# A change to a kernel

A Trainium2 kernel in Tile. Each change is traced through the code before it is run; then its result is given, and at the end why.

## The inputs

From the reference program:

~~~python
D_MODEL = 1024
BATCH = 1
SEQ = 512
DEPTH = 2
N_MIXERS = 2
N_RWKV_LAYERS = (DEPTH + 1) // 2
N_GMLP_LAYERS = DEPTH // 2
N_MEM = 256
RWKV_HEAD = 64
RWKV_HEADS = D_MODEL // RWKV_HEAD
LORA_DECAY = 64
LORA_AAA = 64
LORA_GATE = 160
GN_EPS = 64e-5
GMLP_CHUNK = 128
GMLP_WIDTH = 2 * D_MODEL
GMLP_GROUP_DIM = 128
GMLP_GROUPS = GMLP_WIDTH // GMLP_GROUP_DIM
XATTN_HEADS = 4
XATTN_HEAD_DIM = D_MODEL // XATTN_HEADS
D_FF = 2816
RMS_EPS = 1e-6
kernel_name = "rwkv7_gmlp_interleaved_macaron_memxattn"
~~~

The reference program's inputs, by name, type and shape:

~~~text
x: float32 [1, 512, 1024]
mem: float32 [1, 256, 1024]
mem_norm: float32 [1024]
mem_w_kv: float32 [1024, 2048]
ffn1_norm: float32 [2, 1024]
ffn1_w_in: float32 [2, 1024, 5632]
ffn1_w_out: float32 [2, 2816, 1024]
mix_norm: float32 [2, 1024]
xattn_norm: float32 [2, 1024]
xattn_wq: float32 [2, 1024, 1024]
xattn_wo: float32 [2, 1024, 1024]
ffn2_norm: float32 [2, 1024]
ffn2_w_in: float32 [2, 1024, 5632]
ffn2_w_out: float32 [2, 2816, 1024]
rwkv_mu: float32 [1, 6, 1024]
rwkv_w_rkv: float32 [1, 1024, 3072]
rwkv_w0: float32 [1, 1024]
rwkv_w1: float32 [1, 1024, 64]
rwkv_w2: float32 [1, 64, 1024]
rwkv_a0: float32 [1, 1024]
rwkv_a1: float32 [1, 1024, 64]
rwkv_a2: float32 [1, 64, 1024]
rwkv_g1: float32 [1, 1024, 160]
rwkv_g2: float32 [1, 160, 1024]
rwkv_k_k: float32 [1, 1024]
rwkv_k_a: float32 [1, 1024]
rwkv_r_k: float32 [1, 16, 64]
rwkv_ln_w: float32 [1, 1024]
rwkv_ln_b: float32 [1, 1024]
rwkv_w_o: float32 [1, 1024, 1024]
gmlp_w_uv: float32 [1, 1024, 4096]
gmlp_v_norm: float32 [1, 2048]
gmlp_w_s: float32 [1, 16, 128, 128]
gmlp_b_s: float32 [1, 16, 128]
gmlp_w_o: float32 [1, 2048, 1024]
final_norm: float32 [1024]
~~~

## The kernel

This version passes the check below. Parts that the changes do not touch are left out, as marked.

~~~python
import math
from contextlib import ExitStack
import numpy as np
import concourse.bass as bass
import concourse.tile as tile
from concourse import mybir
F32 = mybir.dt.float32
F32R = mybir.dt.float32r
AF = mybir.ActivationFunctionType
ALU = mybir.AluOpType
PSUM = bass.MemoryType.PSUM
DRAM = bass.MemoryType.DRAM
P = 128
C = 1024
T = 512
NT = T // P
KC = C // P
NF = 22
NMEM = 256
N_L1 = KC * 288
HID = 2048
CH = 64
NCH = T // CH
RMS_EPS = 1e-6
GN_EPS = 64e-5
DECAY = math.exp(-0.5)
MU, W0, A0, KK, KA, RK, VN = 0, 6, 7, 8, 9, 10, 11
NCOL = 13
I_ID, I_MA, I_M32, I_IND, I_SEL = 0, 128, 256, 288, 512
NCON = 640
FFN_GROUPS = (range(0, 6), range(6, 14), range(14, 22))
class Trunk:
    def __init__(self, ctx, tc, ins, out, plan):
# ... lines 34 to 38 left out
        self.const = ctx.enter_context(tc.tile_pool(name="const", bufs=1))
        self.dram = ctx.enter_context(tc.tile_pool(name="dram", bufs=1, space=DRAM))
        self.small = ctx.enter_context(tc.tile_pool(name="small", bufs=2))
        self.con = self.const.tile([P, NCON], F32, name="con")
        nc.sync.dma_start(self.con, ins["consts"])
        self.cols = self.const.tile([P, NCOL, KC], F32, name="cols")
        nc.sync.dma_start(self.cols, ins["cols"])
        self.mhalf = self.const.tile([P, 32], F32, name="mhalf")
        nc.gpsimd.memset(self.mhalf, -0.5)
        self.ident = self.con[:, I_ID : I_ID + P]
        self.kv_scr = [self.dram.tile([P, 1024], F32, name=f"kv_scr{h}") for h in range(4)]
        self.m_scr = self.dram.tile([2, P, 1024], F32, name="m_scr")
        self.mem_todo = True
        self.x_scr = self.dram.tile([NT, P, C], F32, name="x_scr")
    def pool(self, stack, name, bufs, side=None, space=None):
        kw = dict(name=name, bufs=bufs, reuse_waits="tile")
        if side:
            kw["side"] = side
        if space:
            kw["space"] = space
        return stack.enter_context(self.tc.tile_pool(**kw))
    def open_w(self, stack, raw, split):
        self.wraw = self.pool(stack, "wraw", raw)
        self.wspl = self.pool(stack, "wspl", split)
    def open_main(self, stack):
        self.psp = self.pool(stack, "psp", 8, space=PSUM)
        self.open_w(stack, 3, 5)
        self.xp = self.pool(stack, "xp", 1)
        self.actp = self.pool(stack, "actp", 2)
        self.t2 = self.pool(stack, "t2", 2)
        self.tA = self.pool(stack, "tA", 2)
        self.gp = self.pool(stack, "gp", 1)
    def psum(self):
        return self.psp.tile([P, 512], F32, tag="ps", name="ps")
    def act_tile(self, name):
        hi = self.actp.tile([P, KC, T], F32R, tag="a_hi", name=name + "_hi")
        lo = self.actp.tile([P, KC, T], F32R, tag="a_lo", name=name + "_lo")
        return hi, lo
    def split(self, hi, lo, src, eng=None):
        self.nc.scalar.copy(hi, src)
        for i in range(0, hi.shape[-1], 512) if eng is self.nc.gpsimd else ():
            s = slice(i, i + 512)
            eng.tensor_tensor(lo[:, s], src[:, s], hi[:, s].bitcast(F32), ALU.subtract)
        if eng is not self.nc.gpsimd:
            self.nc.vector.tensor_tensor(lo, src, hi.bitcast(F32), ALU.subtract)
    def wload(self, src, n=1024, eng=None):
        raw = self.wraw.tile([P, n], F32, tag="raw", name="wraw")
        self.nc.sync.dma_start(raw, src)
        hi = self.wspl.tile([P, n], F32R, tag="whi", name="whi")
        lo = self.wspl.tile([P, n], F32R, tag="wlo", name="wlo")
        self.split(hi, lo, raw, eng)
        return hi, lo
    def mm3(self, ps, l, r, start, stop):
        mm = self.nc.tensor.matmul
        mm(ps, l[0], r[0], start=start, stop=False)
        mm(ps, l[0], r[1], start=False, stop=False)
        mm(ps, l[1], r[0], start=False, stop=stop)
    def gemm_a(self, ps, w, act, n0=0, n1=T, nk=KC):
        for k in range(nk):
            self.mm3(
                ps[:, n0:n1],
                [q[:, k * P : (k + 1) * P] for q in w],
                [q[:, k, n0:n1] for q in act],
                k == 0,
                k == nk - 1,
            )
    def gemm_b(self, act, src, nch, evac, nt=NT, nbs=2, stag=0, lead=0, first=None):
        nk = 2 * nch
        for nb in range(nbs):
            ps = [self.psum() for _ in range(nt)]
            st = stag if nb == nbs - 1 else nch if lead and nb == 0 else 0
            def step(t, ch, w):
                for a in range(2):
                    k = 2 * ch + a
                    self.mm3(
                        ps[t],
                        [q[:, k, t * P : (t + 1) * P] for q in act],
                        [q[:, a * 512 : (a + 1) * 512] for q in w],
                        k == 0,
                        k == nk - 1,
                    )
# ... lines 120 to 132 left out
    def bcast_row(self, pool, row, n, tag):
        t = pool.tile([P, n], F32, tag=tag, name=tag)
        self.nc.scalar.dma_start(t, row.partition_broadcast(P))
        return t
    def sumsq(self, src, n, eps, prev=None):
        nc = self.nc
        for i in range(0, src.shape[-1], 512):
            junk = self.t2.tile([P, 512], F32, tag="t2b", name="junk")
            ss = self.small.tile([P, 1], F32, tag="ss", bufs=4, name="ss")
            nc.scalar.activation(junk, src[:, i : i + 512], AF.Square, accum_out=ss)
            ms = self.small.tile([P, 1], F32, tag="ms", bufs=8, name="ms")
            nc.vector.tensor_scalar(ms, ss, 1.0 / n, eps if prev is None else prev, ALU.mult, ALU.add)
            prev = ms
        return prev
    def rsqrt(self, ms):
        rs = self.small.tile([P, 1], F32, tag="rs", bufs=4, name="rs")
        self.nc.gpsimd.tensor_tensor(rs, ms, self.mhalf[:, 0:1], ALU.pow)
        return rs
    def rstd(self, src, n, eps):
        return self.rsqrt(self.sumsq(src, n, eps))
    def norm_t(self, src, gain, dst, ms=None, xn=None):
        nc = self.nc
        ms = self.sumsq(src, C, RMS_EPS) if ms is None else self.sumsq(src[:, 512:], C, RMS_EPS, ms)
        rs = self.rsqrt(ms)
        xn = self.tA.tile([P, 1024], F32, tag="xn", name="xn") if xn is None else xn
# ... lines 158 to 160 left out
        def transposes():
            for h in range(2):
                ps = self.psum()
                for j in range(4):
                    k = 4 * h + j
                    nc.tensor.transpose(ps[:, j * P : (j + 1) * P], xn[:, k * P : (k + 1) * P], self.ident)
                dst(h, ps.rearrange("p (k t) -> p k t", k=4))
        return transposes
    def norm_into(self, act, t, src, gain, ms=None):
        def dst(h, ps):
            sl = (slice(None), slice(4 * h, 4 * h + 4), slice(t * P, (t + 1) * P))
            self.split(act[0][sl], act[1][sl], ps)
        return self.norm_t(src, gain, dst, ms)
    def load_x(self, src):
        self.x = self.xp.tile([P, NT, C], F32, tag="x", name="x")
        for t in range(NT):
            self.nc.sync.dma_start(self.x[:, t, :], src[t])
    def begin(self, i):
# ... lines 179 to 185 left out
        if kind == "rwkv":
            self.hT = self.r1.tile([P, KC, T + 1], F32, tag="h", name="hT")
            self.nc.gpsimd.memset(self.hT[:, :, 0:1], 0.0)
            self.pre = self.r1.tile([P, N_L1 + 2 * C], F32, tag="L", name="pre")
            self.nc.scalar.dma_start(self.pre[:, :N_L1], self.ins["lora_1"])
        else:
            self.nT = self.act_tile("nT")
    def norm_next(self, i, t, ms=None):
# ... lines 194 to 196 left out
        if kind == "final":
            ms = self.sumsq(src, C, RMS_EPS) if ms is None else self.sumsq(src[:, 512:], C, RMS_EPS, ms)
            rs = self.rsqrt(ms)
            y = self.tA.tile([P, 1024], F32, tag="xn", name="y")
# ... lines 201 to 205 left out
        elif kind == "rwkv":
            nc.sync.dma_start(self.x_scr[t], src)
            def dst(h, ps):
                nc.scalar.copy(self.hT[:, 4 * h : 4 * h + 4, 1 + t * P : 1 + (t + 1) * P], ps)
            o = N_L1 + (t % 2) * C
            return self.norm_t(src, self.gain, dst, ms, self.pre[:, o : o + C])
        else:
            return self.norm_into(self.nT, t, src, self.gain, ms)
    def add_x(self, scale, final, nxt):
        def evac(t, nb, ps):
            xs = self.x[:, t, nb * 512 : (nb + 1) * 512]
            if scale == 1.0:
                self.nc.vector.tensor_tensor(xs, ps, xs, ALU.add)
            else:
                self.nc.vector.scalar_tensor_tensor(xs, ps, scale, xs, ALU.mult, ALU.add)
            if final and nb == 0:
                if t == 0:
                    self.begin(nxt)
                mss[t] = self.sumsq(xs, C, RMS_EPS)
            if final and nb == 1:
                self.defer.append(self.norm_next(nxt, t, mss[t]))
        mss = {}
        return evac
    def flush(self, n=None):
        for _ in range(len(self.defer) if n is None else n):
            self.defer.pop(0)()
    def ffn(self, l, which, nxt):
# ... lines 233 to 236 left out
        def finish(hT, j, pg, pu):
            s = self.t2.tile([P, T], F32, tag="t2a", name="silu")
            nc.scalar.activation(s, pg, AF.Silu)
            h = self.t2.tile([P, T], F32, tag="t2b", name="h")
            nc.vector.tensor_tensor(h, pu, s, ALU.mult)
            self.split(hT[0][:, j, :], hT[1][:, j, :], h)
        for gi, fs in enumerate(FFN_GROUPS):
# ... lines 244 to 269 left out
            self.gemm_b(
# ... lines 271 to 273 left out
                self.add_x(0.5, last, nxt),
                stag=len(fs) // 2 if last else 0,
            )
    def mem_prep(self):
        nc = self.nc
        self.mem_todo = False
        gain = self.tA.tile([P, C], F32, tag="xn", name="mgain")
        nc.scalar.dma_start(gain, self.ins["mem_norm"].partition_broadcast(P))
        for t in range(2):
            m = self.tA.tile([P, C], F32, tag="m", name="m")
            nc.scalar.dma_start(m, self.ins["mem"][t * P : (t + 1) * P, :])
            def dst(h, ps, t=t):
                o = self.t2.tile([P, 4, P], F32, tag="t2a", name="mo")
                nc.scalar.copy(o, ps)
                d = self.m_scr[h].rearrange("p (k t) -> p k t", k=4)
                nc.scalar.dma_start(d[:, :, t * P : (t + 1) * P], o)
            self.defer.append(self.norm_t(m, gain, dst, xn=m))
    def mem_load(self):
        mT = self.r1.tile([P, 2, KC, NMEM], F32R, tag="h", name="mT")
        for i in range(4):
            raw = self.wraw.tile([P, 512], F32, tag="raw", name="mraw")
            self.nc.sync.dma_start(raw, self.m_scr[i // 2][:, (i % 2) * 512 : (i % 2) * 512 + 512])
            self.split(*[mT[:, j, 2 * i : 2 * i + 2, :].rearrange("p k t -> p (k t)") for j in range(2)], raw)
        self.mT = mT[:, 0], mT[:, 1]
    def mem_k(self):
# ... lines 299 to 301 left out
        for i in range(2 * KC):
# ... lines 303 to 308 left out
            for k in range(4):
# ... lines 310 to 316 left out
                if k % 2 == 1:
                    yield
            if h == 1:
                o = self.mst.tile([P, NMEM], F32, tag="kst", name="kst")
                nc.scalar.copy(o, ps[:, :NMEM])
                nc.sync.dma_start(self.kv_scr[f // 2][:, (f % 2) * 256 : (f % 2) * 256 + 256], o)
    def mem_v(self):
# ... lines 324 to 326 left out
        for i in range(2 * KC):
# ... lines 328 to 333 left out
            for t in range(2):
                self.mm3(ps[t], [q[:, k, t * P : (t + 1) * P] for q in self.mT], w, k == 0, k == KC - 1)
                yield
            if k == KC - 1:
                for t in range(2):
                    for j in range(2):
                        o = self.mst.tile([P, 256], F32, tag="kst", name="vst")
                        nc.scalar.copy(o, ps[t][:, j * 256 : (j + 1) * 256])
                        nc.sync.dma_start(self.kv_scr[2 * nb + j][:, 512 + t * 256 : 768 + t * 256], o)
    def attn(self, l, nxt):
# ... lines 344 to 347 left out
        with ExitStack() as st:
# ... lines 349 to 364 left out
            def scores(h):
                kv[h] = self.wload(self.kv_scr[h])
                out = []
                for tp in range(2):
# ... lines 369 to 380 left out
                    mx = self.small.tile([P, 2], F32, tag="mx", name="mx")
                    nc.vector.tensor_reduce(mx, ps3, mybir.AxisListType.X, ALU.max)
                    nm = self.small.tile([P, 2], F32, tag="nm", name="nm")
                    nc.vector.tensor_scalar(nm, mx, -1.0 / 16.0, None, ALU.mult)
                    sm = self.small.tile([P, 2], F32, tag="sm", name="sm")
                    p = smp.tile([P, 2, NMEM], F32, tag="p", name="p")
# ... lines 387 to 395 left out
                    rc = self.small.tile([P, 2], F32, tag="rc", name="rc")
# ... lines 397 to 401 left out
            def values(h, p):
                ph = ptp.tile([P, 2, T], F32R, tag="ph", name="ph")
                pl = ptp.tile([P, 2, T], F32R, tag="pl", name="pl")
                for mc in range(2):
                    ps = self.psum()
                    for t in range(NT):
                        nc.tensor.transpose(
                            ps[:, t * P : (t + 1) * P], p[t // 2][:, t % 2, mc * P : (mc + 1) * P], self.ident
                        )
# ... lines 411 to 424 left out
            values(3, pend)
            self.gemm_b(oT, lambda nb, ch: wo[nb, ch], 4, self.add_x(1.0, True, nxt), stag=3)
    def gmlp(self, l, nxt):
        nc = self.nc
        ins = self.ins
        nT = self.nT
        with ExitStack() as st:
            vp = self.pool(st, "vp", 1)
            v = vp.tile([P, NT, HID], F32, name="v")
            ws = vp.tile([P, 16, P], F32, name="ws")
            bs = vp.tile([P, 16, P], F32, name="bs")
            nc.scalar.dma_start(ws, ins["gmlp_w_sT"])
            nc.scalar.dma_start(bs.rearrange("p g t -> p (g t)"), ins["gmlp_b_s"].partition_broadcast(P))
            nc.gpsimd.affine_select(
                ws, ws, pattern=[[0, 16], [1, P]], compare_op=ALU.is_ge, fill=0.0, base=0, channel_multiplier=-1
            )
            def evac_v(t, nb, ps):
                nc.scalar.activation(v[:, t, nb * 512 : (nb + 1) * 512], ps, AF.Gelu_apprx_tanh)
                if nb == 3:
                    rs = self.rstd(v[:, t, :], HID, RMS_EPS)
                    nc.vector.tensor_scalar(v[:, t, :], v[:, t, :], rs, None, ALU.mult)
            self.gemm_b(nT, lambda nb, ch: ins["gmlp_w_v"][nb, ch], 4, evac_v, nbs=4, lead=2)
            for half in range(2):
                us = self.act_tile("us")
                for j in range(8):
# ... lines 450 to 452 left out
                    u = self.t2.tile([P, T], F32, tag="t2a", name="u")
                    nc.scalar.activation(u, pu, AF.Gelu_apprx_tanh)
                    pv = self.psum()
                    for t in range(NT):
                        nc.tensor.matmul(
                            pv[:, t * P : (t + 1) * P],
                            v[:, t, g * P : (g + 1) * P],
                            ws[:, g, :],
                            start=True,
                            stop=True,
                        )
                    m = self.t2.tile([P, NT, P], F32, tag="t2b", name="m")
# ... lines 465 to 476 left out
                self.gemm_b(
# ... lines 478 to 480 left out
                    self.add_x(1.0, half == 1, nxt),
                    stag=4 if half == 1 else 0,
                )
    def rwkv(self, st):
        nc = self.nc
        r2 = self.pool(st, "r2", 1)
        self.AR = r2.tile([P, KC, NCH, P], F32, name="AR")
        self.BK = r2.tile([P, KC, NCH, P], F32, name="BK")
        self.D = r2.tile([P, KC, NCH], F32, name="D")
        self.bon = r2.tile([P, NT, 16], F32, name="bon")
        self.sg = r2.tile([P, T], F32, name="sg"), r2.tile([32, T], F32, name="sg2")
        self.TT = [r2.tile([P, 32, 64], F32, name="TT0"), None]
        self.ivp = self.pool(st, "ivp", 1)
        scp = self.pool(st, "scp", 2, side="right", space=PSUM)
        self.sc = lambda: scp.tile([P, 512], F32, tag="sc", name="sc")
# ... lines 496 to 499 left out
    def rwkv_in(self, st, prologue):
        nc, ins = self.nc, self.ins
        col = lambda i, ct: self.cols[:, i, ct : ct + 1]
        hT = self.hT
        AR, BK = self.AR, self.BK
        self.psp = self.pool(st, "psr", 5, space=PSUM)
        acc = self.pool(st, "acc", 1, space=PSUM)
        sc = self.sc
        tmps = ExitStack()
        tp = self.pool(tmps, "tp", 2)
        mm = nc.tensor.matmul
        act = nc.scalar.activation
        omu = self.const.tile([P, 6, KC], F32, name="omu")
        nc.vector.tensor_scalar(omu, self.cols[:, 0:6, :], -1.0, 1.0, ALU.mult, ALU.add)
        oka = self.const.tile([P, KC], F32, name="oka")
        nc.vector.tensor_scalar(oka, self.cols[:, KA, :], -1.0, 1.0, ALU.mult, ALU.add)
        nkk = self.const.tile([P, KC], F32, name="nkk")
        nc.vector.tensor_scalar(nkk, self.cols[:, KK, :], -1.0, None, ALU.mult)
        ind = self.const.tile([P, 224], F32R, name="ind")
        nc.vector.tensor_copy(ind, self.con[:, I_IND : I_IND + 224])
        sel = self.const.tile([P, P], F32R, name="sel")
        nc.vector.tensor_copy(sel, self.con[:, I_SEL : I_SEL + P])
        c3 = lambda ap: ap.rearrange("p (c t) -> p c t", c=NCH)
        halves = (slice(0, 64), slice(64, 128))
        def xmix(m, ct):
            t1 = tp.tile([P, T], F32, tag="xm1", name="xm1")
            act(t1, hT[:, ct, 0:T], AF.Identity, scale=col(MU + m, ct))
            xm = tp.tile([P, T], F32, tag="xm2", name="xm2")
            nc.vector.scalar_tensor_tensor(
                xm, hT[:, ct, 1 : T + 1], omu[:, m, ct : ct + 1], t1, ALU.mult, ALU.add
            )
            return xm
        ep_ = self.pool(tmps, "ep_", 1)
        def tmp(tag, dt=F32):
            return ep_.tile([P, T + 1], dt, tag=tag, name=tag, bufs=1 + (tag[0] == "s"))
        with ExitStack() as sl:
            lp = self.pool(sl, "lora", 1)
            lx = self.pool(sl, "lx", 6)
            scm, twa = tmp("fe")[:, :T], tmp("em")[:, :T]
            nc.gpsimd.memset(scm, 1.0)
            nc.gpsimd.memset(c3(scm)[:, :, 0:1], 0.0)
            w2 = lp.tile([P, C], F32, name="w2")
            nc.scalar.dma_start(w2, ins["lora_2"])
            w2s = [lp.tile([P, C], F32R, name=f"w2{i}") for i in range(2)]
            self.split(*w2s, w2)
            tws = [lp.tile([P, T], F32R, name=f"tw{i}") for i in range(2)]
            w1 = self.pre[:, :N_L1].rearrange("p (k m) -> p k m", k=KC)
            pwa, pg, pg2 = [self.psum() for _ in range(3)]
            for half in range(2):
                s = slice(256 * half, 256 * half + 256)
                for ct in range(KC):
                    f = dict(start=ct == 0, stop=ct == KC - 1)
                    h = hT[:, ct, 256 * half + 1 : 256 * half + 257]
                    dx = lx.tile([P, 256], F32, tag="dx", bufs=3, name="dx")
                    nc.gpsimd.tensor_tensor(dx, hT[:, ct, s], h, ALU.subtract)
                    xw, xa, xg = [lx.tile([P, 256], F32, tag="xm", name="xm") for _ in range(3)]
                    for m, z in ((1, xw), (4, xa), (5, xg)):
                        nc.vector.scalar_tensor_tensor(z, dx, col(MU + m, ct), h, ALU.mult, ALU.add)
                    mm(pwa[0:64, s], w1[:, ct, 0:64], xw, **f)
                    mm(pwa[64:128, s], w1[:, ct, 64:128], xa, **f)
                    mm(pg[0:64, s], w1[:, ct, 128:192], xg, **f)
                    mm(pg[64:128, s], w1[:, ct, 192:256], xg, **f)
                    mm(pg2[0:32, s], w1[:, ct, 256:288], xg, **f)
                self.flush()
            act(twa[0:64], pwa[0:64, :], AF.Tanh)
            nc.vector.tensor_copy(twa[64:128], pwa[64:128, :])
            self.split(*tws, twa)
            sg, sg2 = self.sg
            act(sg, pg, AF.Sigmoid)
            act(sg2, pg2[:32, :], AF.Sigmoid)
            L = self.r1.tile([P, KC, T], F32, tag="L", name="L")
            for ct in range(KC):
                cs = slice(ct * P, ct * P + P)
                ps = self.psum()
                self.mm3(ps, [z[0:64, cs] for z in w2s], [z[0:64] for z in tws], True, True)
                s = lx.tile([P, T], F32, tag="s", bufs=2, name="s")
                act(s, ps, AF.Sigmoid, bias=col(W0, ct))
                nc.vector.tensor_tensor_scan(L[:, ct, :], scm, s, 0.0, ALU.mult, ALU.add)
                ps = self.psum()
                self.mm3(ps, [z[64:128, cs] for z in w2s], [z[64:128] for z in tws], True, True)
                act(AR[:, ct, :, 64:128], c3(ps), AF.Sigmoid, bias=col(A0, ct))
            act(self.D, L.rearrange("p k (c t) -> p k c t", c=NCH)[:, :, :, CH - 1], AF.Exp, scale=-DECAY)
        xsp = self.pool(st, "xsp", 8, side="right")
        queue, inv = [], [self.inverse(0), self.inverse(1)]
        now = [0]
        ready, ahead = [False, False], list(range(8))
        def pump(n=1):
            for _ in range(n):
                while queue:
                    if next(queue[0], 1) is None:
                        break
                    queue.pop(0)
            if inv[0] is not None:
                if ready[0] and now[0] >= 0 and next(inv[0], 1) is not None:
                    inv[0] = None
            elif inv[1] is not None and ready[1] and (ahead or self.ttp):
                ahead[:1] = []
                if next(inv[1], 1) is not None:
                    inv[1] = None
        def headsums(ps, parts, eng):
            vs, hs = {}, {}
            for i in range(6):
                if i < 4:
                    vs[i] = parts(i)
                if 0 <= i - 2 < 4:
                    l = ind[:, 32 * (5 - i) : 32 * (5 - i) + P]
                    for j, z in enumerate(hs.pop(i - 2)):
                        mm(ps, l, z, start=i == 2 and j == 0, stop=i == 5 and j == 1)
                if 0 <= i - 1 < 4:
                    hs[i - 1] = tmp("sh", F32R)[:, :T], tmp("sl", F32R)[:, :T]
                    self.split(*hs[i - 1], vs.pop(i - 1), eng)
                yield
        def post_k(nb):
            pn = acc.tile([P, 512], F32, tag="acc", name="pn")
            def part(i):
                ct = 4 * nb + i
                raw, a = AR[:, ct, :, 0:64], AR[:, ct, :, 64:128]
                sq = tmp("sq")[:, :T]
                act(c3(sq), raw, AF.Square, scale=col(KK, ct))
                fe, em = tmp("fe")[:, :T], tmp("em")[:, :T]
                act(em, L[:, ct, :], AF.Exp, scale=DECAY)
                act(c3(fe), a, AF.Identity, scale=col(KA, ct), bias=oka[:, ct : ct + 1])
                nc.vector.tensor_tensor(fe, fe, em, ALU.mult)
                nc.gpsimd.tensor_tensor(a, a, c3(em), ALU.mult)
                for par, rows in enumerate(halves):
                    ko = 64 - 64 * par
                    eng = nc.gpsimd if par else nc.vector
                    eng.tensor_tensor(BK[rows, ct, :, ko : ko + 64], raw[rows], c3(fe[rows]), ALU.mult)
                return sq
            yield from headsums(pn, part, nc.vector)
            n1 = tmp("sq")[:, :T]
            nc.vector.tensor_scalar(n1, pn, 1e-24, None, ALU.max)
            n2 = tmp("fe")[:, :T]
            nc.vector.transpose(n2, n1)
            n3 = tmp("em")[:, :T]
            nc.gpsimd.memset(n3, 0.0)
            b3 = lambda ap: ap.rearrange("p (b h) -> p b h", b=16)[:, :, 0:2]
            yield
            act(b3(n2), b3(n2), AF.Sqrt)
            nc.vector.reciprocal(b3(n3), b3(n2))
            yield
            n4 = tmp("sq")[:, :T]
            nc.vector.transpose(n4, n3)
            ih = tmp("sh", F32R)[:, :T]
            il = tmp("sl", F32R)[:, :T]
            self.split(ih, il, n4)
            yield
            yield
            for i in range(4):
                ct = 4 * nb + i
                rs = slice(32 * i, 32 * i + 32)
                ps = sc()
                mm(ps, sel[rs], ih[rs], start=True, stop=False)
                mm(ps, sel[rs], il[rs], start=False, stop=True)
                ep = tmp("em")
                act(ep[:, 1:], L[:, ct, :], AF.Exp, scale=-DECAY)
                nc.gpsimd.memset(c3(ep[:, 0:T])[:, :, 0:1], 1.0)
                kn = tmp("fe")[:, :T]
                raw, a = AR[:, ct, :, 0:64], AR[:, ct, :, 64:128]
                nc.vector.scalar_tensor_tensor(c3(kn), raw, nkk[:, ct : ct + 1], c3(ps), ALU.mult, ALU.mult)
                nc.gpsimd.tensor_tensor(raw, c3(kn), c3(ep[:, 0:T]), ALU.mult)
                for par, rows in enumerate(halves):
                    bo = 64 * par
                    nc.vector.scalar_tensor_tensor(
                        BK[rows, ct, :, bo : bo + 64], a[rows], -1.0, c3(kn[rows]), ALU.mult, ALU.mult
                    )
                yield
            ready[nb] = True
        def post_r(nb):
            pb = acc.tile([P, 512], F32, tag="acc", name="pb")
            def part(i):
                ct = 4 * nb + i
                ep = tmp("em")[:, :T]
                act(ep, L[:, ct, :], AF.Exp, scale=-DECAY)
                r = AR[:, ct, :, 64:128]
                nc.vector.tensor_tensor(r, r, c3(ep), ALU.mult)
                q = tmp("sq")[:, :T]
                for par, rows in enumerate(halves):
                    ko = 64 - 64 * par
                    nc.vector.scalar_tensor_tensor(
                        c3(q[rows]),
                        r[rows],
                        self.cols[rows, RK, ct : ct + 1],
                        BK[rows, ct, :, ko : ko + 64],
                        ALU.mult,
                        ALU.mult,
                    )
                return q
            yield from headsums(pb, part, nc.gpsimd)
            bs = tmp("sq")[:, :T]
            nc.vector.tensor_copy(bs, pb)
            yield
            ps = sc()
            for t in range(NT):
                nc.tensor.transpose(ps[:, t * P : (t + 1) * P], bs[:, t * P : (t + 1) * P], self.ident)
            nc.vector.tensor_copy(
                self.bon[:, :, 8 * nb : 8 * nb + 8].rearrange("p t (i h) -> p t i h", i=4),
                ps.rearrange("p (t i h) -> p t i h", t=NT, i=4)[:, :, :, 0:2],
            )
        def evac_k(nb, f, ps):
            nc.scalar.copy(AR[:, 4 * nb + f, :, 0:64], c3(ps))
            if f == 3:
                queue.append(post_k(nb))
        def evac_r(nb, f, ps):
            if f == 0:
                while not ready[nb]:
                    pump()
            nc.scalar.copy(AR[:, 4 * nb + f, :, 64:128], c3(ps))
            if f == 3:
                queue.append(post_r(nb))
        def evac_v(nb, t, ps):
            if nb == 0 and t == 0:
                while queue:
                    pump()
                tmps.close()
                self.v = self.r1.tile([P, NT, C], F32, tag="L", name="v")
            nc.scalar.copy(self.v[:, t, nb * 512 : (nb + 1) * 512], ps)
            if nb == 0 and t == 3:
                queue.append(prologue())
        projs = ((2, 1, evac_k), (0, 0, evac_r), (3, 2, evac_v))
        steps = [(p, nb, k) for p in range(3) for nb in range(2) for k in range(KC)]
        xs, ws = {}, {}
        def prepare(i):
            if i >= len(steps):
                return
            p, nb, k = steps[i]
            m, wi, _ = projs[p]
            ws[i] = self.wload(ins["rwkv_w_rkv"][wi, nb, k // 2][:, (k % 2) * 512 : (k % 2) * 512 + 512], 512, nc.gpsimd if p == 2 or (p == 1 and k % 9 == 1) else nc.vector)
            if nb == 0:
                xm = xmix(m, k)
                xh = xsp.tile([P, 2, T], F32R, tag="xs", name="xs")
                nc.scalar.copy(xh[:, 0], xm)
                nc.gpsimd.tensor_tensor(xh[:, 1], xm, xh[:, 0].bitcast(F32), ALU.subtract)
                xs[p, k] = xh[:, 0], xh[:, 1]
        prepare(0)
        prepare(1)
        for i, (p, nb, k) in enumerate(steps):
            if k == 0:
                ps = [self.psum() for _ in range(4)]
            x, w = xs[p, k], ws.pop(i)
            for f in range(4):
                fs = slice(f * P, (f + 1) * P)
                if p == 2:
                    self.mm3(ps[f], [z[:, fs] for z in x], w, k == 0, k == KC - 1)
                else:
                    self.mm3(ps[f], [z[:, fs] for z in w], x, k == 0, k == KC - 1)
            prepare(i + 2)
            now[0] = i
            pump()
            pump()
            if k == KC - 1:
                for f in range(4):
                    projs[p][2](nb, f, ps[f])
        while queue or inv[0] is not None:
            pump()
        return inv[1] or iter(())
    def inverse(self, q):
        nc = self.nc
        AR, BK, ivp = self.AR, self.BK, self.ivp
        sc = lambda: self.sc()
        rows = (slice(0, 64), slice(64, 128))
        m32 = self.con[:, I_M32 : I_M32 + 32]
        MD = ivp.tile([P, 32, 32], F32, tag="MD", name="MD")
        LT = ivp.tile([P, 32, 32], F32, tag="LT", name="LT")
        for k in range(4):
            ct = 4 * q + k
            ps = sc().rearrange("p (h t) -> p h t", h=8)
            for c in range(NCH):
                for par in range(2):
                    r0 = 64 * par
                    nc.tensor.matmul(
                        ps[r0 : r0 + 32, c, :],
                        BK[rows[par], ct, c, r0 : r0 + 32],
                        AR[rows[par], ct, c, 0:64],
                        start=True,
                        stop=True,
                    )
                    nc.tensor.matmul(
                        ps[r0 + 32 : r0 + 64, c, 0:32],
                        BK[rows[par], ct, c, r0 + 32 : r0 + 64],
                        AR[rows[par], ct, c, 32:64],
                        start=True,
                        stop=True,
                    )
            hs = slice(8 * k, 8 * k + 8)
            nc.vector.tensor_tensor(
                MD[:, hs, :], ps[:, :, 0:32], m32.unsqueeze(1).to_broadcast([P, 8, 32]), ALU.mult
            )
            for r0 in (0, 64):
                nc.scalar.copy(LT[r0 : r0 + 32, hs, :], ps[r0 : r0 + 32, :, 32:64])
            yield
        M2 = ivp.tile([P, 32, 32], F32, tag="M2", name="M2")
        nc.vector.transpose(M2, MD.rearrange("p h t -> p t h"))
        X = ivp.tile([P, 32, 32], F32, tag="X", name="X")
        nc.gpsimd.memset(X, 0.0)
        nc.gpsimd.memset(X.rearrange("p t s -> p (t s)")[:, 0:1024:33], 1.0)
        nc.vector.tensor_copy(X[:, 1:32, 0:1], M2[:, 1:32, 0:1])
        work = 0
        for s in range(1, 31):
            n = 31 - s
            tmp = ivp.tile([P, 256], F32, tag="tmp", name="tmp")
            tv = tmp[:, : n * (s + 1)].rearrange("p (t j) -> p t j", t=n)
            nc.vector.tensor_tensor(
                tv,
                M2[:, s + 1 : 32, s : s + 1].to_broadcast([P, n, s + 1]),
                X[:, s : s + 1, 0 : s + 1].to_broadcast([P, n, s + 1]),
                ALU.mult,
            )
            xs = X[:, s + 1 : 32, 0 : s + 1]
            nc.vector.tensor_tensor(xs, xs, tv, ALU.add)
            work += n * (s + 1) + 64
            if work > 380:
                work = 0
                yield
        if self.TT[q] is None:
            self.TT[q] = self.ttp.tile([P, 32, 64], F32, name="TT1")
        TT = self.TT[q]
        A2 = ivp.tile([P, 32, 32], F32, tag="MD", name="A2")
        H = ivp.tile([P, 32, 32], F32, tag="M2", name="H")
        nc.vector.transpose(A2.rearrange("p h s -> p s h"), X.rearrange("p t s -> p s t"))
        yield
        XT = ivp.tile([P, 32, 32], F32, tag="M2", name="XT")
        nc.vector.transpose(XT.rearrange("p h t -> p t h"), X)
        yield
        for r0 in (0, 64):
            r1 = r0 + 32
            nc.scalar.copy(TT[r0 : r0 + 32, :, 0:32], XT[r0 : r0 + 32])
            nc.scalar.copy(TT[r1 : r1 + 32, :, 32:64], XT[r1 : r1 + 32])
            nc.gpsimd.memset(TT[r1 : r1 + 32, :, 0:32], 0.0)
        yield
        for step in range(2):
            for b in range(4):
                ps = sc().rearrange("p (h t) -> p h t", h=16)
                hs = slice(8 * b, 8 * b + 8)
                for h in range(8 * b, 8 * b + 8):
                    for r0 in (0, 64):
                        r1 = r0 + 32
                        if step == 0:
                            o, l, r = ps[r1 : r1 + 32, h % 8, :], LT[r0:r1, h, :], A2[r0:r1, h, :]
                        else:
                            o, l, r = ps[r0:r1, h % 8, :], H[r1 : r1 + 32, h, :], TT[r1 : r1 + 32, h, 32:64]
                        nc.tensor.matmul(o, l, r, start=True, stop=True)
                for r0 in (0, 64):
                    r1 = r0 + 32
                    if step == 0:
                        nc.scalar.copy(H[r1 : r1 + 32, hs, :], ps[r1 : r1 + 32, 0:8])
                    else:
                        nc.scalar.copy(TT[r0:r1, hs, 32:64], ps[r0:r1, 0:8])
                yield
    def rwkv_scan(self, st):
        nc, ins = self.nc, self.ins
        AR, BK, D = self.AR, self.BK, self.D
        sg, sg2 = self.sg
        sc = self.sc
        rows = (slice(0, 64), slice(64, 128))
        mm = nc.tensor.matmul
        cof = lambda q: slice(4 * q, 4 * q + 4)
        def load_par(q):
            p4 = c1.tile([P, 4, 512], F32, tag="par", name="par")
            hs = slice(512 * q, 512 * q + 512)
            for i, k in enumerate(("rwkv_ln_w", "rwkv_ln_b")):
                nc.scalar.dma_start(p4[:, i], ins[k][hs].partition_broadcast(P))
            nc.scalar.dma_start(p4[:, 2], ins["rwkv_g2"][0:P, hs])
            nc.scalar.dma_start(p4[:32, 3], ins["rwkv_g2"][P:160, hs])
            return p4
        def load_v(n):
            q, c = divmod(n, NCH)
            t, tr = c // 2, slice((c % 2) * 64, (c % 2) * 64 + 64)
            SV = cps[n % 2].tile([P, 2, 4, 64], F32, tag="SV", name="SV")
            AV = cps[n % 2].tile([P, 2, 4, 64], F32, tag="AV", name="AV")
            vv = self.v[tr, t, 512 * q : 512 * q + 512].rearrange("p (k a i) -> p a k i", k=4, a=2)
            for par in range(2):
                nc.sync.dma_start(SV[rows[1 - par], par], vv[:, par])
                nc.sync.dma_start(AV[rows[1 - par], par], vv[:, par])
                if c == 0:
                    nc.gpsimd.memset(SV[rows[par], par], 0.0)
            return SV, AV
        def new_m(n):
            return cps[n % 2].tile([P, 2, 4, P], F32, tag="M", name="M")
        def score(n, M, par):
            q, c = divmod(n, NCH)
            ps = sc().rearrange("p (k j) -> p k j", k=4)
            for i in range(4):
                ct = 4 * q + i
                mm(ps[:, i], BK[rows[par], ct, c, :], AR[rows[par], ct, c, :], start=True, stop=True)
            mA = self.con[:, I_MA : I_MA + P].unsqueeze(1).to_broadcast([P, 4, P])
            nc.vector.tensor_tensor(M[:, par], ps, mA, ALU.mult)
            nc.scalar.copy(M[rows[par], par, :, 0:64], AR[rows[par], cof(q), c, 0:64])
            nc.scalar.copy(rz[n % 2][rows[par], par], AR[rows[par], cof(q), c, 64:128])
        def decayed(n):
            q, c = divmod(n, NCH)
            b = BK[:, cof(q), c, :]
            nc.gpsimd.tensor_tensor(b, b, D[:, cof(q), c : c + 1].to_broadcast([P, 4, P]), ALU.mult)
        def turned(n):
            q, c = divmod(n, NCH)
            ps = sc()
            for i in range(4):
                nc.tensor.transpose(ps[:, i * P : (i + 1) * P], BK[:, 4 * q + i, c, :], self.ident)
            BT = cps[n % 2].tile([P, 4, P], F32, tag="BT", name="BT")
            nc.scalar.copy(BT.rearrange("p k j -> p (k j)"), ps)
            return BT
        def gate(t, q, p4):
            lnw, lnb, g2a, g2b = [p4[:, i] for i in range(4)]
            hs = slice(512 * q, 512 * q + 512)
            v = self.v[:, t, hs]
            v3 = v.rearrange("p (h i) -> p h i", h=8)
            nc.gpsimd.tensor_tensor(
                v3, v3, self.bon[:, t, 8 * q : 8 * q + 8].unsqueeze(2).to_broadcast([P, 8, 64]), ALU.mult
            )
            nc.gpsimd.tensor_tensor(v, v, lnb, ALU.add)
            yield
            ps = sc()
            mm(ps, sg[:, t * P : (t + 1) * P], g2a, start=True, stop=False)
            mm(ps, sg2[:, t * P : (t + 1) * P], g2b[:32], start=False, stop=True)
            yield
            gw = c1.tile([P, 512], F32, tag="gw", name="gw")
            nc.vector.tensor_tensor(gw, ps, lnw, ALU.mult)
            nc.vector.tensor_tensor(v, v, ps, ALU.mult)
            gws[t, q] = gw
        def epilogue(t, q, py):
            y3 = py.rearrange("p (h i) -> p h i", h=8)
            bc = lambda ap: ap.unsqueeze(2).to_broadcast([P, 8, 64])
            small = lambda tag: self.small.tile([P, 8], F32, tag=tag, name=tag)
# ... lines 923 to 926 left out
            nc.vector.tensor_scalar(mn, s1, 1.0 / 64, None, ALU.mult)
            yield
            f = c1.tile([P, 512], F32, tag="yc", name="yc")
            yc = f.rearrange("p (h i) -> p h i", h=8)
            nc.vector.tensor_tensor(yc, y3, bc(mn), ALU.subtract)
            sq = c1.tile([P, 512], F32, tag="sq", name="sq")
            nc.scalar.activation(sq, f, AF.Square)
            yield
            s2 = small("g3")
            nc.vector.tensor_reduce(s2, sq.rearrange("p (h i) -> p h i", h=8), mybir.AxisListType.X, ALU.add)
            vr = small("g4")
            nc.vector.tensor_scalar(vr, s2, 1.0 / 64, GN_EPS, ALU.mult, ALU.add)
            rs = small("g5")
            nc.gpsimd.tensor_tensor(rs, vr, self.mhalf[:, 0:8], ALU.pow)
            nc.vector.tensor_tensor(f, f, gws.pop((t, q)), ALU.mult)
            yield
            nc.vector.tensor_tensor(yc, yc, bc(rs), ALU.mult)
            nc.vector.tensor_tensor(v, v, f, ALU.add)
        def prologue():
            nonlocal cur, M, BT
            new_set()
            yield
            cur = load_v(0)
            M = new_m(0)
            yield
            score(0, M, 0)
            yield
            score(0, M, 1)
            decayed(0)
            yield
            self.mem_load()
            yield
            BT = turned(0)
            yield
        def new_set():
            cps.append(self.pool(st, f"cp{len(cps)}", 1))
            rz.append(cps[-1].tile([P, 2, 4, 64], F32, name="rz"))
            nc.gpsimd.memset(rz[-1], 0.0)
        cps, rz = [], []
        cur = M = BT = None
# ... lines 967 to 976 left out
        def sm():
            return smp.tile([P, 2, 64], F32, tag="sm", name="sm")
        fill = self.mem_k()
        side, gates, gws = [], [], {}
        def pump():
            for s in side, gates:
                if s and next(s[0], 1) is not None:
                    s.pop(0)
            next(inv1, None)
        p4 = load_par(0)
        S0D = None
        py = None
        for n in range(2 * NCH):
# ... lines 990 to 997 left out
            SV, AV = cur
            tt = self.TT[q]
            nx = None if end else load_v(n + 1)
            nm = None if end else new_m(n + 1)
            es = []
            for s in range(2):
                p1 = sm()
                for i in range(2):
                    for par in range(2):
                        k = 2 * s + i
                        mm(p1[rows[par], i, :], M[:, par, k, 0:64], SV[:, par, k, :], start=True, stop=True)
                e1 = cq.tile([P, 2, 64], F32, tag="e1", bufs=3, name="e1")
                if s:
                    nc.scalar.copy(e1, p1)
                else:
                    nc.vector.tensor_copy(e1, p1)
                es.append(e1)
# ... lines 1015 to 1018 left out
            for s in range(2):
                p2 = sm()
                for i in range(2):
                    for par in range(2):
                        r = rows[par]
                        mm(p2[r, i, :], tt[r, (2 * s + i) * NCH + c, :], es[s][r, i, :], start=True, stop=True)
                cs = slice(2 * s, 2 * s + 2)
                nc.vector.tensor_copy(AV[rows[0], 0, cs, :], p2[rows[0]])
                nc.scalar.copy(AV[rows[1], 1, cs, :], p2[rows[1]])
            if not end:
                score(n + 1, nm, 1)
# ... lines 1030 to 1033 left out
            if not last:
                S1D = cq.tile([P, 4, 64], F32, tag="S0D", name="S0D")
                for s in range(2):
                    cs = slice(2 * s, 2 * s + 2)
                    p3 = sm()
                    for i in range(2):
                        for par in range(2):
                            k = 2 * s + i
                            mm(
                                p3[rows[par], i, :],
                                BT[:, k, 64 * par : 64 * par + 64],
                                AV[:, par, k, :],
                                start=True,
                                stop=True,
                            )
                    for par in range(2):
                        r = rows[par]
                        dst = nx[0][r, par, cs, :]
                        if S0D is None:
                            nc.vector.tensor_copy(dst, p3[r])
                        else:
                            nc.vector.tensor_tensor(dst, p3[r], S0D[r, cs, :], ALU.add)
                if c + 2 < NCH:
                    for par in range(2):
                        r = rows[par]
                        nc.gpsimd.tensor_tensor(
                            S1D[r],
                            nx[0][r, par],
# ... lines 1062 to 1064 left out
                S0D = S1D
            else:
                S0D = None
            next(fill, None)
            pump()
            if c % 2 == 0:
                gates.append(gate(c // 2, q, p4))
                py = yp.tile([P, 512], F32, tag="y", name="y")
            t0 = (c % 2) * 64
            for i in range(4):
                for par in range(2):
                    o = py[t0 : t0 + 64, (2 * i + par) * 64 : (2 * i + par) * 64 + 64]
                    mm(o, rz[n % 2][:, par, i, :], SV[:, par, i, :], start=True, stop=False)
                    mm(o, M[:, par, i, 64:128], AV[:, par, i, :], start=False, stop=True)
            if c % 2 == 1:
                side.append(epilogue(c // 2, q, py))
# ... lines 1081 to 1084 left out
            if not end and c + 2 != NCH:
                BT = turned(n + 1)
# ... lines 1087 to 1093 left out
    def rwkv_out(self, nxt):
        nc = self.nc
        yT = self.act_tile("yT")
        def turn(t):
            def go():
                for h in range(2):
                    ps = self.psum()
                    for j in range(4):
                        k = 4 * h + j
                        nc.tensor.transpose(ps[:, j * P : (j + 1) * P], self.v[:, t, k * P : (k + 1) * P], self.ident)
                    sl = (slice(None), slice(4 * h, 4 * h + 4), slice(t * P, (t + 1) * P))
                    self.split(yT[0][sl], yT[1][sl], ps.rearrange("p (k t) -> p k t", k=4))
            return go
        self.defer = [turn(t) for t in range(NT)]
        self.flush(2)
        self.gemm_b(
            yT,
            lambda nb, ch: self.ins["rwkv_w_o"][nb, ch],
            4,
            self.add_x(1.0, True, nxt),
            stag=4,
            lead=1,
# ... lines 1116 to 1146 left out
PLAN = [
# ... lines 1148 to 1157 left out
def _consts():
    p = np.arange(P)[:, None]
    c = np.zeros((P, NCON), np.float32)
    c[:, I_ID : I_ID + P] = np.eye(P)
    t = np.arange(64)[None, :]
    c[:, I_MA : I_MA + 64] = (p % 64) < t
    c[:, I_MA + 64 : I_MA + 128] = (p % 64) <= t
    c[:, I_M32 : I_M32 + 32] = (p % 32) < t[:, :32]
    for par in range(2):
        c[64 * par : 64 * par + 64, I_IND + 96 + par] = 1
        c[par::32, I_SEL + 64 * par : I_SEL + 64 * par + 64] = 1
    return c
# ... lines 1170 to 1172 left out
    def a_type(w):
        k, n = w.shape[-2] // P, w.shape[-1] // P
        w = w.reshape(*w.shape[:-2], k, P, n, P)
        d = w.ndim
        w = w.transpose(*range(d - 4), d - 2, d - 3, d - 4, d - 1)
        return cc(w.reshape(*w.shape[:-2], k * P))
    def b_type(w):
        k, n = w.shape[-2] // 256, w.shape[-1] // 512
        w = w.reshape(*w.shape[:-2], k, 2, P, n, 512)
        d = w.ndim
        w = w.transpose(*range(d - 5), d - 2, d - 5, d - 3, d - 4, d - 1)
        return cc(w.reshape(*w.shape[:-2], 1024))
# ... lines 1185 to 1232 left out
def build(tc, ins, out, plan=PLAN):
    with ExitStack() as ctx:
        Trunk(ctx, tc, ins, out, plan).run()
def kernel(**inputs):
# ... lines 1237 to 1240 left out
    for name, a in _layout(inputs).items():
        arrays[f"in_{name}_dram"] = a
        args[name] = nc.dram_tensor(
            f"in_{name}_dram", a.shape, mybir.dt.from_np(a.dtype), kind="ExternalInput"
        ).ap()
    out = nc.dram_tensor("out_0_dram", (T, C), F32, kind="ExternalOutput").ap()
# ... lines 1247 to 1251 left out
~~~

## The check

Each version is built for the chip and then run in the instruction-level simulator with its race detector on. The run must end, and the outputs must be finite and agree with the reference within bounds. A version can fail by a data race, a semaphore race, a deadlock, NaN or inf, wrong values, a read of memory that it has not written, or a refusal by the build. The simulator fills memory that was never written with NaN and refuses most reads of bytes that still belong to an earlier tile. Tile gives a tile its slot at its first write; tiles of one tag take their slots in the order in which the code first writes them, while other ready work may be reordered; a deadlock over slots is found when the kernel is built.

## Change 1, to the kernel above

~~~diff
--- before.py
+++ after.py
@@ -619,7 +619,7 @@
                 fe, em = tmp("fe")[:, :T], tmp("em")[:, :T]
                 act(em, L[:, ct, :], AF.Exp, scale=DECAY)
                 act(c3(fe), a, AF.Identity, scale=col(KA, ct), bias=oka[:, ct : ct + 1])
-                nc.vector.tensor_tensor(fe, fe, em, ALU.mult)
+                (nc.gpsimd if nb else nc.vector).tensor_tensor(fe, fe, em, ALU.mult)
                 nc.gpsimd.tensor_tensor(a, a, c3(em), ALU.mult)
                 for par, rows in enumerate(halves):
                     ko = 64 - 64 * par
@@ -672,7 +672,7 @@
                 ep = tmp("em")[:, :T]
                 act(ep, L[:, ct, :], AF.Exp, scale=-DECAY)
                 r = AR[:, ct, :, 64:128]
-                nc.vector.tensor_tensor(r, r, c3(ep), ALU.mult)
+                nc.gpsimd.tensor_tensor(r, r, c3(ep), ALU.mult)
                 q = tmp("sq")[:, :T]
                 for par, rows in enumerate(halves):
                     ko = 64 - 64 * par
@@ -765,22 +765,11 @@
             ct = 4 * q + k
             ps = sc().rearrange("p (h t) -> p h t", h=8)
             for c in range(NCH):
-                for par in range(2):
-                    r0 = 64 * par
-                    nc.tensor.matmul(
-                        ps[r0 : r0 + 32, c, :],
-                        BK[rows[par], ct, c, r0 : r0 + 32],
-                        AR[rows[par], ct, c, 0:64],
-                        start=True,
-                        stop=True,
-                    )
-                    nc.tensor.matmul(
-                        ps[r0 + 32 : r0 + 64, c, 0:32],
-                        BK[rows[par], ct, c, r0 + 32 : r0 + 64],
-                        AR[rows[par], ct, c, 32:64],
-                        start=True,
-                        stop=True,
-                    )
+                for r in rows:
+                    b = BK[r, ct, c, r.start : r.stop]
+                    nc.tensor.matmul(ps[r, c, :], b, AR[r, ct, c, 0:64], start=True, stop=True)
+                if c == 3:
+                    yield
             hs = slice(8 * k, 8 * k + 8)
             nc.vector.tensor_tensor(
                 MD[:, hs, :], ps[:, :, 0:32], m32.unsqueeze(1).to_broadcast([P, 8, 32]), ALU.mult
~~~

### Trace

1. The diff in order.
 - post_k `part`: the in-place product `fe = fe * em` moves to GpSimd when nb is 1. It touches tags "fe" and "em" of `ep_`, each [128, 512] in use.
 - post_r `part`: `r = r * ep` moves to GpSimd on AR[:, ct, :, 64:128] and tag "em".
 - `inverse`: four matmuls per c (two 32-row outputs per parity) become two, each a 64x64 product into `ps[r, c, :]`. PSUM tag "sc" and the reads of BK and AR are touched.
 - `inverse`: a new `yield` after c == 3, while the "sc" tile is partly written.

2. Are the moved operands legal on GpSimd? `fe`, `em` and `ep` come from `tmp`, an SBUF pool, and AR is an SBUF tile in r2. None is in PSUM, the memory that the Trainium skill's PSUM page closes to GpSimd. All are F32, and c3(ep) is [128, 8, 64] against r's [128, 8, 64]. Legal.

3. Do the neighbours see the GpSimd results? For nb = 1, ScalarE writes em and fe, then GpSimd multiplies. Next GpSimd forms `a * em`, and both VectorE and GpSimd read `fe[rows]` into BK. The parity halves keep their partitions, and each Q7 core handles its own 16 partitions. Tile tracks these accesses and supplies the waits. In post_r, `r` is written on GpSimd and then read by the VectorE `scalar_tensor_tensor`, again a tracked read after write. Every name is written before its first read: fe by Identity, em by Exp, r by evac_r. No gap opens.

4. Shapes and lifetime of the new matmul operands. `rows` is (slice(0,64), slice(64,128)). For the first, b = BK[0:64, ct, c, 0:64]; for the second, b = BK[64:128, ct, c, 64:128]. Both are [64, 64]. The moving operand is AR[r, ct, c, 0:64]. The output is ps[r, c, :] with 64 columns; c = 7 ends at column 512, exactly one 2 KiB bank. post_k writes `-a * kn` to BK[rows, ct, c, bo:bo+64] with bo = 0 or 64, so these are the b columns, present once ready[nb] is set.

5. Flags: each matmul has start=True, stop=True and writes fresh columns of its own 64 partitions. Clearing has_written bits leaves earlier data alone, and nothing accumulates. The two row tiles write partitions 0-63 and 64-127, hence different quadrants of the bank. The row-tile collision in the PSUM page concerns the same bank and quadrant, so it is not met.

6. Can the mid-tile yield deadlock "sc", which has 2 slots? The suspended ps holds one slot until its MD and LT reads are traced. In rwkv_in all generators advance through `pump`: the queue head first, then one inverse step. post_k's last loop takes one `sc()` per step, and post_r takes one near its end. Between the half yield and the resume, one other tile takes the second slot and its readers are traced in that same step. The inverse then resumes and reads ps. The count of live tiles stays at 2.

7. Could inverse(1) be suspended in mid-tile when the scan begins, where sc tiles are also traced between pumps? `ahead` allows 8 advances, and the score phase now yields 2 * 4 = 8 times. The eighth yield follows the reads for k = 3, so the allowance ends with no half-filled tile.

8. Are those 8 advances made early enough? post_k(0) is queued after i = 7. It yields 6 + 1 + 1 + 2 + 4 = 14 times, so ready[0] comes at the fifteenth pump, in i = 15. inverse(0) has 8 score yields, roughly 16 to 18 from the substitution, then 1 + 1 + 1 + 8: about 36. Two pumps per step end it near i = 33. ready[1] comes in i = 23. inverse(1) then gets its 8 advances by about i = 38, inside the 48 steps. post_r(1), queued after i = 31, takes one sc in that span. No cycle over slots shows.

9. Are reads of BK in inverse overtaken by `decayed`? decayed(0) is traced in the prologue, queued after i = 43 or so, and changes cof(0) only. The score phase of inverse(0) ended long before. Closed.

10. Which values land where in ps? Take par 0, with entry (s, t) = b_s · AR_t. Before, rows 0-31 held s = 0..31 with t = 0..63. Rows 32-63 held, in columns 0:32, s = 32..63 against `AR[rows[par], ct, c, 32:64]`, so t = 32..63. That second write placed the lower diagonal block at columns 0:32.

11. Now ps[0:64, c, 0:64] is the plain product. Rows 32-63, columns 0:32 hold s = 32..63 against t = 0..31. The lower diagonal block sits at columns 32:64 instead. Parity 1 is the same at partitions 96-127.

12. Does the reader follow the move? The unchanged line is `nc.vector.tensor_tensor(MD[:, hs, :], ps[:, :, 0:32], m32..., ALU.mult)`. It reads columns 0:32 for all 128 partitions. The mask is (p % 32) < t. At partition 33, column 5 it passes 1 < 5 and keeps the entry s = 33, t = 5, where s = 33, t = 37 is required. The kept entry lies on the non-causal side of the 64-step chunk.

13. Could a later step discard those partitions? LT copies only rows r0:r0+32, columns 32:64, still correct. But MD is transposed to M2, the substitution builds X, and `TT[r1 : r1 + 32, :, 32:64]` is copied from `XT[r1 : r1 + 32]`. Step 1 also uses this TT block as moving operand for TT[r0:r1, :, 32:64]. The scan multiplies `tt[r, ...]` by es into AV, which enters y and the state. All chunks, all heads and both q are affected; the first chunk is c = 0, k = 0.

14. Are the false entries finite? They carry exp(DECAY * (L_s - L_t)) with s up to 63 steps after t, multiplied along chains in the substitution. A strong decay could overflow this; the `cols` values for W0 are not printed. With mild decays everything stays finite but wrong.

15. Weighing: no race, slot cycle, illegal operand or unwritten read was found. The certain fault is the lower diagonal block read from the wrong columns, on every schedule. Wrong values are the forecast, with overflow to inf as the lesser possibility.

Verdict before the run: it gives wrong values (chance of passing: 2 in 100).

### Result

The version produced NaN or inf.

~~~text
NonfiniteError: tmp_4026 has 4 nonfinite elements, 0.01220703125%
~~~

## Trying a fix

Steps 11 and 12 name the misplaced block, and step 14 the overflow. The message's 4 nonfinite elements at 0.01220703125% imply 32768 elements, which is the size of `tmp` [P, 256] in the substitution. Each 32-row group has to read its own diagonal block.

~~~diff
--- before.py
+++ after.py
@@ -772,7 +772,12 @@
                     yield
             hs = slice(8 * k, 8 * k + 8)
-            nc.vector.tensor_tensor(
-                MD[:, hs, :], ps[:, :, 0:32], m32.unsqueeze(1).to_broadcast([P, 8, 32]), ALU.mult
-            )
+            for r0 in (0, 32, 64, 96):
+                rb, o = slice(r0, r0 + 32), r0 % 64
+                nc.vector.tensor_tensor(
+                    MD[rb, hs, :],
+                    ps[rb, :, o : o + 32],
+                    m32[rb].unsqueeze(1).to_broadcast([32, 8, 32]),
+                    ALU.mult,
+                )
             for r0 in (0, 64):
                 nc.scalar.copy(LT[r0 : r0 + 32, hs, :], ps[r0 : r0 + 32, :, 32:64])
~~~

Rows 32-63 and 96-127 now take columns 32:64, the block that the deleted matmuls used to place in columns 0:32, so MD holds its former values. All operands of each product start in one quadrant, and ps is fully written. Four VectorE reads replace one, before the same yield, so the count of "sc" tiles is unchanged. The GpSimd moves and the mid-tile yield remain the smaller risk. Chance of passing: 91 in 100.

The patched version passed the check.

The pass confirms that the columns MD reads were the fault, and the patch cures it; the patched version was not run on a chip. It keeps the merged matmuls, the yield and the GpSimd moves, and gives up one full-height read for four of 32 rows. Splitting the matmuls as before would also mend it, but would take back the merge. No run tested the GpSimd moves or the yield alone.

## Why change 1 failed

The rule comes from the code: a producer and its reader must agree on the columns of each row group. Before the change the matmul with `AR[rows[par], ct, c, 32:64]` placed the lower diagonal block where `ps[:, :, 0:32]` looked for it. The arithmetic is the code's own, so a chip would take the same wrong block and be harmed (not run).

The trace in hindsight. Steps 10 to 13 reached the wrong block. Step 14 named the overflow but did not estimate it, and step 15 ranked it as the lesser outcome. W0 is not printed, but the sigmoid is positive for any W0, the kept entries reverse the decay's sign, and 30 trips of `xs + tv` compound them. At an average sigmoid of 0.5, an adjacent link already grows by about e^9.7, apart from the vectors' own magnitudes, while fp32 ends near e^88.7. "up to 63 steps" is also wrong for kept entries: the maximum is 31. The exponent in step 14 is one step short as well: `raw` is multiplied by `c3(ep[:, 0:T])`, which holds the decay of the step before, so it is DECAY * (L_s - L_(t-1)). For an adjacent link that spans 32 steps, which gives the 9.7.

Step 8 overcounts the substitution. The `work > 380` test yields 13 times, after s = 3, 5, ..., 25 and 28, not 16 to 18. inverse(0) thus yields 8 + 13 + 3 + 8 = 32 times, and ends in i = 31. inverse(1) has its 8 advances by i = 35. Step 9 puts the prologue "after i = 43 or so"; it is queued after i = 39. Neither slip changes a conclusion.

Step 3's reason "each Q7 core handles its own 16 partitions" is false too. In a Pool compute instruction the cores are counted from the operand's start partition, so for nb = 1 the par = 1 product, which starts at partition 64, has other cores read the `fe` that the full-width product wrote. Only a wait that covers that product, or an explicit drain, covers this. The patched version keeps the same lines and passed, so it is not the fault found here.

To carry over. When several matmuls are merged into one, check which block now lies in the columns an unchanged reader takes. If the wrong block reverses a decay's sign and feeds a recurrence, estimate link growth times chain length against the fp32 limit before forecasting finite values.
